# A change to a kernel

A Trainium2 kernel in raw Bass. Each change is traced through the code before it is run; then its result is given, and at the end why.

## The inputs

From the reference program:

~~~python
D_MODEL = 1024
BATCH = 1
SEQ = 256
DEPTH = 2
N_HEADS = 16
HEAD_DIM = D_MODEL // N_HEADS
ROPE_THETA = 10000.0
NORM_EPS = 1e-6
PLE_DIM = 256
N_MIXERS = 2
N_MOBA_LAYERS = (DEPTH + 1) // 2
N_NSA_LAYERS = DEPTH // 2
NEG_INF = -1e30
FORCE_SCORE = 1e30
MOBA_BLOCK = 256
MOBA_TOPK = 3
MOBA_Q_CHUNK = 16
MOBA_IN = 4 * D_MODEL
NSA_KV_GROUPS = 4
NSA_HEADS_PER_GROUP = N_HEADS // NSA_KV_GROUPS
NSA_KV_DIM = NSA_KV_GROUPS * HEAD_DIM
NSA_N_BRANCH = 3
CMP_LEN = 32
CMP_STRIDE = 16
CMP_HIDDEN = 4 * HEAD_DIM
SEL_BLOCK = 64
SEL_TOPN = 16
WINDOW = 512
NSA_Q_CHUNK = 64
NSA_IN = D_MODEL + 2 * NSA_N_BRANCH * NSA_KV_DIM + NSA_N_BRANCH * N_HEADS + D_MODEL
DEPTH_2 = 1
CHUNK = 64
MIX_WIDTH = D_MODEL
LRU_WIDTH = MIX_WIDTH // 2
LRU_BLOCKS = 8
LRU_BLOCK = LRU_WIDTH // LRU_BLOCKS
CONV_WIDTH = 4
LRU_C = 8.0
ATT_WIDTH = MIX_WIDTH - LRU_WIDTH
ATT_HEADS = 8
ATT_HEAD_DIM = ATT_WIDTH // ATT_HEADS
LEFT_CHUNKS = 8
BAND_CHUNKS = LEFT_CHUNKS + 1
REL_CLIP = 128
MEM_LEN = 256
def setup_inputs(seed=0):
    out = dict(first_inputs(seed))
    for name, value in second_inputs(seed + 1).items():
        if name != "x":
            out[name + "_2"] = value
    return out
def setup_inputs(seed=0):
    import zlib
    import numpy as np
    out = dict(_drawn_inputs(seed))
    spreads = {}
    factors = {'norm_gain': 6.655,
     'moba_q_gain': 8.0,
     'moba_k_gain': 8.0,
     'nsa_q_gain': 8.0,
     'nsa_k_gain': 8.0,
     'ple_gate_gain': 64.0,
     'gate_a_b_2': 64.0,
     'gate_x_b_2': 64.0,
     'norm_grp_a_2': 30.632,
     'norm_grp_b_2': 32.336,
     'norm_cross_2': 8.0,
     'norm_mem_2': 8.0,
     'norm_ffn_2': 28.376,
     'norm_final_2': 7.966,
     'norm_mix_2': 8.0,
     'conv_b_2': 8.0,
     'expert_u_2': 2.77}
    for name, (base, spread) in spreads.items():
        noise = np.random.default_rng([zlib.crc32(name.encode()), seed]).standard_normal(out[name].shape)
        drawn = base * np.exp(spread * noise) if base else spread * noise
        out[name] = __import__('jax').numpy.asarray(drawn.astype(out[name].dtype))
    for name, factor in factors.items():
        out[name] = (out[name] * factor).astype(out[name].dtype)
    return out
~~~

## The kernel

This version passes the check below. Parts that the changes do not touch are left out, as marked.

~~~python
import numpy as np
import concourse.bass as bass
from concourse import mybir
from contextlib import ExitStack
FP32 = mybir.dt.float32
F32R = mybir.dt.float32r
U32 = mybir.dt.uint32
ALU = mybir.AluOpType
ACT = mybir.ActivationFunctionType
AX = mybir.AxisListType
P = 128
T = 256
TT = T // P
D = 1024
KT = D // P
CW = 512
HEADS, HD = 16, 64
GROUPS = 4
EPS = 1e-6
# ... lines 20 to 22 left out
RING = 4
# ... lines 24 to 29 left out
MEM_HEADS, MEM_HD = 4, 256
# ... lines 31 to 34 left out
def first_of(name):
    return STREAM.index(name)
TAKER = ["V" if s in ("moba_out", "nsa_out", "mix_out", "mem_o") else "-" if s == "cmp" else "A" for s in STREAM]
def taken_before(c, who):
    return 2 * sum(1 for s in TAKER[:max(c, 0)] if s == who)
def columns(**widths):
    at, out = 0, {}
# ... lines 42 to 45 left out
KEEP, NKEEP = columns(ident=128, iota=128, iota16=16)
TAB, NTAB = columns(cos=2 * 64, sin=2 * 64, cmp_cos=64, cmp_sin=64, causal=256, zeros=256,
                    cmp_mask=2 * 4 * 128, chunk_mask=256, half=2)
NORMS = ["norm0", "ple_gain0", "norm1", "ple_gain1", "mix", "grp", "mem", "cross", "ffn"]
SML, NSML = columns(**{n: 8 for n in NORMS}, moba_q=64, moba_k=64, nsa_q=64, nsa_k1=64, nsa_k2=64, nsa_k0=64,
                    conv_w=16, conv_b=4, gate_a_b=4, gate_x_b=4, lam=4, pe=32, pT=2 * 2 * 256)
FRT, NFRT = columns(bias=8 * 256, wp=2 * 2048, w2=256, glw=8 * 48, bd=2 * 4 * 128)
def build(nc, x_d, mem_d, keep_d, tab_d, sml_d, frt_d, final_d, w_d, sk_d, ex_d, out_d):
    ctx = ExitStack()
    with ctx:
        def sb(name, shape, dt=FP32):
            return ctx.enter_context(nc.sbuf_tensor(name, shape, dt))
        def sem(name):
            return ctx.enter_context(nc.semaphore(name))
# ... lines 60 to 68 left out
        gact = sb("gact", [P, 2, T])
# ... lines 70 to 77 left out
        R = arena[:, base:base + 8192]
        rows = R.rearrange("p (t n) -> p t n", t=TT)
        QT = arena[:, base + 8192:base + 10240].rearrange("p (b t) -> p b t", t=T)
        KTb = arena[:, base + 10240:base + 12288].rearrange("p (b t) -> p b t", t=T)
        OR = arena[:, base + 12288:base + 14336].rearrange("p (t n) -> p t n", t=TT)
        S = arena[:, base + 14336:base + 16384]
        at_tab = base + 16384
        tab = arena[:, at_tab:at_tab + NTAB]
        sml = arena[:, at_tab + NTAB:at_tab + NTAB + NSML]
        frt = arena[:, at_tab + NTAB + NSML:at_tab + NTAB + NSML + NFRT]
# ... lines 88 to 93 left out
        def sm(name):
            return tb(name, SML, sml)
# ... lines 96 to 99 left out
        cosT = tb("cos").rearrange("p (t d) -> p t d", t=TT)
        sinT = tb("sin").rearrange("p (t d) -> p t d", t=TT)
        cmp_mask = tb("cmp_mask").rearrange("p (t g n) -> p t g n", t=TT, g=GROUPS)
        pT = sm("pT").rearrange("p (l k t) -> p l k t", l=2, k=2)
# ... lines 104 to 108 left out
        ss, var, root, rinv, tmp = (sc8[:, 16 * i:16 * i + 16] for i in range(5))
        mx = sc8[:, 80:84]
        sums = sc8[:, 84:96]
        rsum = sc8[:, 192:196]
        x_scale = sc8[:, 196:198]
        x_scale2 = sc8[:, 198:200]
        gl = sc8[:, 96:192].rearrange("p (t n) -> p t n", t=TT)
# ... lines 116 to 121 stand in the diff
        sk_loaded, final_loaded = sem("sk_loaded"), sem("final_loaded")
        hi_ready, lo_ready = sem("hi_ready"), sem("lo_ready")
        hThi_ready = sem("hThi_ready")
        hTlo_pool, hTlo_dve = sem("hTlo_pool"), sem("hTlo_dve")
        ftlo_pool, ftlo_dve = sem("ftlo_pool"), sem("ftlo_dve")
        uhi_ready, ulo_ready, vhi_ready, vlo_ready, ghi_ready, glo_ready = (
            sem(n) for n in ("uhi_ready", "ulo_ready", "vhi_ready", "vlo_ready", "ghi_ready", "glo_ready"))
        hotA, hotG, hotB, x_kept = sem("hotA"), sem("hotG"), sem("hotB"), sem("x_kept")
        ex_loaded = [sem(f"ex_loaded{i}") for i in range(XRING)]
        proj_done, takenA, takenV = sem("proj_done"), sem("takenA"), sem("takenV")
        rows_ready, tr_done, tr_taken = sem("rows_ready"), sem("tr_done"), sem("tr_taken")
        ss_ready, var_ready, root_ready = sem("ss_ready"), sem("var_ready"), sem("root_ready")
        scale_ready = sem("scale_ready")
        s_done, m_ready, p_ready, pt_done, pt_ready, o_done, o_taken = (
            sem(n) for n in ("s_done", "m_ready", "p_ready", "pt_done", "pt_ready", "o_done", "o_taken"))
        ple_done, ple_taken = sem("ple_done"), sem("ple_taken")
# ... lines 138 to 144 stand in the diff
        bias_ready = sem("bias_ready")
        sc_done, top_ready, g_exp = sem("sc_done"), sem("top_ready"), sem("g_exp")
        hot_ready, wt_done, wt_taken = sem("hot_ready"), sem("wt_done"), sem("wt_taken")
        a_done, a_gelu, g_ready, v_done = sem("a_done"), sem("a_gelu"), sem("g_ready"), sem("v_done")
        out_ready, out_stored = sem("out_ready"), sem("out_stored")
        vchain, achain = sem("vchain"), sem("achain")
        block = ctx.enter_context(nc.Block())
        odd_moba = [rows[:, b // 4, 256 * (b % 4):256 * (b % 4) + T] for b in range(8)]
        odd_nsa = [rows[:, b // 2, 1024 + 256 * (b % 2):1024 + 256 * (b % 2) + T] for b in range(4)]
        odd_nsa.append(rows[:, 0, 1536:1536 + T])
# ... lines 155 to 198 left out
        def groups_mem():
            for h0 in range(0, MEM_HEADS, 2):
                for t in range(TT):
                    jobs = [dict(q=[QT[:, 2 * h + k, P * t:P * t + P] for k in range(2)],
                                 k=[KTb[:, 2 * h + k, :] for k in range(2)], nk=T, mask=tb("zeros"),
                                 scale=MEM_HD ** -0.5,
# ... lines 205 to 208 left out
        for groups in (groups_moba, groups_nsa, groups_chunk, groups_mem):
            FIRST_JOB.append(n_jobs)
            PHASES.append([])
            for g in groups():
                for slot, j in enumerate(g["jobs"]):
# ... lines 214 to 216 left out
        def sum_of(j):
            at = 4 * (j["number"] % 3) + j["slot"]
            return sums[:, at:at + 1]
        def destinations(c):
# ... lines 221 to 226 stand in the diff
            if s == "mix_in":
                if i == 4:
                    return [vmix[:, t, :] for t in range(TT)]
                if i == 0:
# ... lines 231 to 235 left out
            if s in ("mem_k", "mem_q", "query"):
                dst = {"mem_k": KTb, "mem_q": QT, "query": QP}[s]
                return [dst[:, 4 * i + 2 * j:4 * i + 2 * j + 2, :] for j in range(2)]
# ... lines 239 to 244 stand in the diff
        xc = R[:, 1056:2080].rearrange("p (b t) -> p b t", b=4)
        gg = R[:, 2080:3104].rearrange("p (b t) -> p b t", b=4)
        ri = R[:, 3104:5152].rearrange("p (g b t) -> p g b t", g=2, b=4)
        la = R[:, 5152:6176].rearrange("p (b t) -> p b t", b=4)
        lb = R[:, 6176:7200].rearrange("p (b t) -> p b t", b=4)
        iota4 = tb("iota", KEEP, keep).unsqueeze(1).to_broadcast([P, 4, P])
# ... lines 251 to 255 left out
        V16 = tab[:, 0:512].rearrange("p (t b n) -> p t b n", t=TT, b=16)
        I16u = tab[:, 512:1024].bitcast(U32).rearrange("p (t b n) -> p t b n", t=TT, b=16)
        I16 = tab[:, 1024:1536].rearrange("p (t b n) -> p t b n", t=TT, b=16)
        TS = S[:, 768:896].rearrange("p (h n) -> p h n", h=PH)
        POS = S[:, 896:1024].bitcast(U32).rearrange("p (h n) -> p h n", h=PH)
# ... lines 261 to 270 left out
        twice = QT.rearrange("p b t -> p (b t)").rearrange("p (t n) -> p t n", t=TT)
        cmp_rows = KTb[:, 5, :]
        def tr_rows(src, out, gain):
            for t in range(TT):
                for h in range(2):
                    yield dict(blocks=[src[:, t, P * (4 * h + b):P * (4 * h + b) + P] for b in range(4)],
                               at=(slice(None), slice(4 * h, 4 * h + 4), slice(P * t, P * t + P)),
                               out=out[:, 4 * h:4 * h + 4, P * t:P * t + P],
                               gain=None if gain is None else sm(gain)[:, 4 * h:4 * h + 4], rows=t + 1)
# ... lines 280 to 329 left out
        def tr_base(name):
            i = NAMES.index(name)
            return sum(len(g) for _, g, _ in TR[:i]), sum(r for _, _, r in TR[:i])
        def tr_all(name):
            return tr_base(name)[0] + len(TR[NAMES.index(name)][1])
        final = arena[:, 0:D]
        @block.sync
        def _(sp_):
            sp_.dma_start(x, x_d).then_inc(x_loaded, 16)
            sp_.dma_start(keep[:, :], keep_d).then_inc(tab_loaded, 16)
            sp_.dma_start(sml, sml_d).then_inc(tab_loaded, 16)
            def load(u):
                if u >= RING:
                    sp_.wait_ge(lo_ready, u - RING + 1)
# ... lines 344 to 352 stand in the diff
                    sp_.dma_start(OR, mem_d).then_inc(mem_loaded, 16)
                if u == 2 * first_of("query"):
                    sp_.wait_ge(o_done, FIRST_JOB[3] + len(PHASES[3]))
                    sp_.dma_start(subk.rearrange("p b n -> p (b n)"), sk_d).then_inc(sk_loaded, 16)
                load(u)
            sp_.wait_ge(wt_done, T // 4)
            for i in range(XRING):
                sp_.dma_start(xslots[i], ex_d[i]).then_inc(ex_loaded[i], 16)
            ex_rounds = ex_d[2:].rearrange("(g j) p n -> j g p n", j=XBODY)
            for i in range(XRING, 2 + XBODY):
                sp_.wait_ge(vlo_ready, i - XRING + 1)
                sp_.dma_start(xslots[i % XRING], ex_d[i]).then_inc(ex_loaded[i % XRING], 16)
            with sp_.Fori(1, (N_KEYS - 2) // XBODY) as g:
                for j in range(XBODY):
                    sp_.wait_ge(vlo_ready, g * XBODY + (2 + j - XRING + 1))
                    sp_.dma_start(xslots[(2 + j) % XRING], ex_rounds[j, bass.ds(g, 1)].rearrange("o p n -> (o p) n"))\
                       .then_inc(ex_loaded[(2 + j) % XRING], 16)
            sp_.wait_ge(a_done, N_KEYS)
            sp_.wait_ge(g_ready, N_KEYS)
            sp_.dma_start(final, final_d).then_inc(final_loaded, 16)
            sp_.wait_ge(out_ready, 1)
            sp_.dma_start(out_d, x).then_inc(out_stored, 16)
            sp_.wait_ge(out_stored, 16)
# ... lines 376 to 382 left out
        def _(pe):
            mm = nc.tensor.matmul
            def transposes(name):
                groups, signals = tr_base(name)
                for i, g in enumerate(TR[NAMES.index(name)][1]):
                    n = groups + i
                    pe.wait_ge(rows_ready, signals + g["rows"])
# ... lines 390 to 401 left out
            def project(c):
                if c >= 2:
                    if taken_before(c - 1, "A"):
                        pe.wait_ge(takenA, taken_before(c - 1, "A"))
                    if taken_before(c - 1, "V"):
                        pe.wait_ge(takenV, taken_before(c - 1, "V"))
                for half in range(2):
# ... lines 409 to 414 left out
                    for i, j in order:
# ... lines 416 to 422 left out
                        for k in range(KT):
                            first, final = i == 0 and k == 0, i == 2 and k == KT - 1
                            if c in ACROSS:
                                last = mm(bank[2 * (c % 2) + half][:, T * j:T * j + T], w[:, k, P * j:P * j + P],
                                          h[:, k, :], start=first, stop=final)
                            else:
                                last = mm(bank[2 * (c % 2) + j][:, UC * half:UC * half + UC],
# ... lines 430 to 434 left out
                    project(c)
            def activations(name):
                pe.wait_ge(hThi_ready, parts_all(name))
# ... lines 438 to 444 stand in the diff
                        n = 4 * layer + 2 * half + t
                        if n >= 2:
                            pe.wait_ge(ple_taken, n - 1)
                        for k in range(2):
                            last = mm(bank[6 + t][:, :], pT[:, layer, k, P * t:P * t + P],
                                      wp[:, layer, k, CW * half:CW * half + CW], start=(k == 0), stop=(k == 1))
                        last.then_inc(ple_done, 1)
            def attention(phase):
                jobs, n0 = PHASES[phase], FIRST_JOB[phase]
                for i in range(len(jobs) + 3):
                    if i < len(jobs):
# ... lines 456 to 458 left out
                        for k in range(len(j["q"])):
                            last = mm(bank[6 + n % 2][:, 0:j["nk"]], j["q"][k], j["k"][k], start=(k == 0),
                                      stop=(k == len(j["q"]) - 1))
                        last.then_inc(s_done, 1)
                    if 0 <= i - 2 < len(jobs):
                        j, n = jobs[i - 2], n0 + i - 2
                        pe.wait_ge(p_ready, n + 1)
                        for b in range(j["nk"] // P):
                            last = nc.tensor.transpose(bank[4 + n % 2][:, P * b:P * b + P],
                                                       Psb[n % 3][:, P * b:P * b + P], ident)
                        last.then_inc(pt_done, 1)
                    if i >= 3:
# ... lines 471 to 476 left out
                        for b in range(nb):
                            last = mm(bank[2 + j["number"] % 2][:, dv * j["slot"]:dv * (j["slot"] + 1)], PTsb[n % 2][:, b, :], j["v"][b], start=(b == 0),
                                      stop=(b == nb - 1))
                        last.then_inc(o_done, 1)
            pe.wait_ge(tab_loaded, 32)
# ... lines 482 to 487 stand in the diff
            pe.wait_ge(takenA, taken_before(first_of("moba_out"), "A"))
            attention(0)
            transposes("moba_o")
# ... lines 491 to 498 left out
            for t in range(TT):
                for k in range(KT):
                    last = mm(bank[6][:, 48 * t:48 * t + 48], hT[:, k, P * t:P * t + P], glw[:, k, :],
                              start=(k == 0), stop=(k == KT - 1))
            last.then_inc(gl_done, 1)
            c = first_of("nsa_in")
# ... lines 505 to 519 stand in the diff
                for half in range(2):
                    u = 2 * (first_of("cmp") + v) + half
                    pe.wait_ge(hi_ready, u + 1)
                    pe.wait_ge(lo_ready, u + 1)
                    wh, wl = (w[:, half, :].rearrange("p (a n) -> p a n", a=8) for w in (whi, wlo))
                    for i, (f, w) in enumerate(((FThi, wh), (FThi, wl), (FTlo, wh))):
                        if i == 2:
                            pe.wait_ge((ftlo_pool, ftlo_dve)[half], v + 1)
                        for a in range(8):
                            last = mm(bank[6 + v][:, 0:256], f[:, 8 * half + a, :], w[:, a, :],
                                      start=(half == 0 and a == 0 and i == 0), stop=(half == 1 and a == 7 and i == 2))
                    last.then_inc(proj_done, 1)
                transposes(("nsa_q", "nsa_k")[v])
# ... lines 533 to 544 left out
            pe.wait_ge(cmp_ready, 1)
# ... lines 546 to 568 left out
            pe.wait_ge(takenA, taken_before(first_of("mix_out"), "A"))
# ... lines 570 to 581 left out
            pe.wait_ge(takenA, taken_before(first_of("mem_o"), "A"))
# ... lines 583 to 589 left out
            for q in range(5):
                if q < 4:
                    project(first_of("query") + q)
                if q > 0:
                    pe.wait_ge(takenA, taken_before(first_of("query") + q, "A"))
# ... lines 595 to 624 left out
            def out_tile(j, final):
                for t in range(TT):
                    for h in range(2):
                        at = slice(D + CW * h, D + CW * h + CW)
# ... lines 629 to 647 left out
        def _(pool):
            G = nc.gpsimd
            before = {2 * first_of(chunk) + (2 if first_of(chunk) else 1): stage for stage, chunk in SPLIT.items()}
            for u in range(2 * NCHUNK):
                if u in before:
                    n0 = parts_before(before[u])
                    for i, g in enumerate(TR[NAMES.index(before[u])][1][:2]):
                        pool.wait_ge(hThi_ready, n0 + i + 1)
                        G.tensor_tensor(hTlo[g["at"]], hT[g["at"]], hThi[g["at"]], ALU.subtract).then_inc(hTlo_pool, 1)
# ... lines 657 to 661 left out
                G.tensor_tensor(wlo[:, u % 2, :], slots[u % RING], whi[:, u % 2, :], ALU.subtract).then_inc(lo_ready, 1)
# ... lines 663 to 675 left out
        def _(act):
            A = nc.scalar.activation
            count = [0, 0, 0]
            def step(ins):
                count[0] += 1
                ins.then_inc(achain, 1)
                act.wait_ge(achain, count[0])
            def roots(n):
                count[1] += 1
                act.wait_ge(var_ready, count[1])
                A(root[:, 0:n], var[:, 0:n], ACT.Sqrt).then_inc(root_ready, 1)
# ... lines 687 to 694 left out
            def split():
# ... lines 696 to 699 left out
                act.wait_ge(w_loaded[u % RING], 16 * (u // RING + 1))
                if u >= 2:
                    act.wait_ge(proj_done, u - 1)
                A(whi[:, u % 2, :], slots[u % RING], ACT.Copy).then_inc(hi_ready, 1)
# ... lines 704 to 706 left out
            def take(c, func=ACT.Copy, scale=1.0):
                if c not in ACROSS:
                    split_on(c)
                for j, dst in enumerate(destinations(c)):
                    if c in ACROSS:
# ... lines 712 to 717 stand in the diff
                        A(dst, src, func, scale=half_of[:, 0:1])
                        A(QT[:, 4 + 2 * j:6 + 2 * j, :], src, func, scale=half_of[:, 1:2]).then_inc(takenA, 1)
                    else:
                        A(dst, src, func, scale=scale if isinstance(scale, float) else scale[:, j:j + 1]).then_inc(takenA, 1)
            def take_all(name, func=ACT.Copy, scale=1.0):
                for c in range(first_of(name), first_of(name) + STREAM.count(name)):
                    take(c, func, scale)
            def attention(phase):
                jobs, n0 = PHASES[phase], FIRST_JOB[phase]
                for i in range(len(jobs) + 2):
                    if i < len(jobs):
# ... lines 729 to 732 left out
                        A(Psb[n % 3][:, 0:j["nk"]], Msb[n % 2][:, 0:j["nk"]], ACT.Exp, bias=mx[:, n % 4:n % 4 + 1],
                          scale=-1.0, accum_out=sum_of(j)).then_inc(p_ready, 1)
                    if i >= 2:
# ... lines 736 to 739 left out
                        A(PTsb[n % 2][:, 0:j["nk"] // P, :],
                          bank[4 + n % 2][:, 0:j["nk"]].rearrange("p (b q) -> p b q", q=P), ACT.Copy).then_inc(pt_ready, 1)
            act.wait_ge(x_loaded, 16)
            squares(x, D, scratch=OR[:, 0])
            split()
            split()
            roots(2)
# ... lines 747 to 754 stand in the diff
            attention(0)
            for c in range(2):
                split_on(first_of("moba_out") + c)
            act.wait_ge(takenV, taken_before(first_of("ple0"), "V"))
            squares(x, D, scratch=OR[:, 0])
            roots(2)
# ... lines 761 to 764 left out
            roots(2)
            act.wait_ge(scale_ready, 3)
            act.wait_ge(gl_done, 1)
            for t in range(TT):
                last = A(gl[:, t, :], bank[6][:, 48 * t:48 * t + 48], ACT.Exp, scale=x_scale2[:, t:t + 1])
# ... lines 770 to 777 stand in the diff
                A(hid[v], bank[6 + v][:, 0:256], ACT.Gelu_apprx_tanh).then_inc(hid_gelu, 1)
            for v in range(2):
                act.wait_ge(hidT_done, v + 1)
                A(hidT[v], bank[6 + v][:, 256:512], ACT.Copy).then_inc(hidT_ready, 1)
            roots(1)
            act.wait_ge(takenA, taken_before(first_of("cmp"), "A"))
            act.wait_ge(tr_done, tr_all("nsa_k"))
            A(rows[:, :, 0:1024], rows[:, :, 2560:3584], ACT.Tanh, scale=0.5).then_inc(z_ready, 1)
# ... lines 786 to 788 left out
            act.wait_ge(takenV, taken_before(first_of("ple1"), "V"))
            squares(x, D, scratch=OR[:, 0])
            roots(2)
# ... lines 792 to 795 left out
            act.wait_ge(lam_v, 1)
            A(sp[:, 1, :], sp[:, 0, :], ACT.Exp, scale=-1.0).then_inc(lam_a, 1)
            act.wait_ge(lam_v, 2)
# ... lines 799 to 805 stand in the diff
            for g in range(2):
                act.wait_ge(ri_done, g + 1)
                for b in range(4):
                    last = A(ri[:, g, b, :], bank[6 + b // 2][:, T * (b % 2):T * (b % 2) + T], ACT.Exp, scale=-1.0,
# ... lines 810 to 826 left out
            act.wait_ge(takenV, taken_before(first_of("mem_k"), "V"))
# ... lines 828 to 835 left out
            act.wait_ge(takenV, taken_before(first_of("query"), "V"))
# ... lines 837 to 853 left out
            def gate_row(r, gate):
                A(onehot[:, r, 0, 3, :], onehot[:, r, 0, 3, :], ACT.Copy, scale=gate).then_inc(hotG, 1)
            def w_out(r, to):
                A(to, bank[6 + r % 2][:, :].rearrange("p (t n) -> p t n", t=4), ACT.Copy).then_inc(wt_taken, 1)
# ... lines 858 to 874 left out
            def gelu(i):
                A(gact[:, i % 2, :], bank[4 + i % 2][:, 0:T], ACT.Gelu_apprx_tanh).then_inc(a_gelu, 1)
            def hi_v(i):
                A(whi[:, i % 2, D:2 * D], xslots[i % XRING][:, D:2 * D], ACT.Copy).then_inc(vhi_ready, 1)
            def hi_g(i):
                A(ghi[:, i % 2, :], gact[:, i % 2, :], ACT.Copy).then_inc(ghi_ready, 1)
# ... lines 881 to 903 left out
        def _(dve):
            V = nc.vector
            count = [0, 0]
            def step(ins):
                count[0] += 1
                ins.then_inc(vchain, 1)
                dve.wait_ge(vchain, count[0])
            def rsqrt(n, inv):
                count[1] += 1
                V.tensor_scalar(var[:, 0:n], ss[:, 0:n], inv, EPS, ALU.mult, ALU.add).then_inc(var_ready, 1)
# ... lines 914 to 920 left out
            def row_norm(src, dst, width, parts, signal=rows_ready):
# ... lines 922 to 924 left out
                for t in range(TT):
                    for q in range(parts):
                        at = slice(width * q, width * q + width)
# ... lines 928 to 936 left out
            def take_transposed(name):
                n0 = tr_base(name)[0]
                for i, g in enumerate(TR[NAMES.index(name)][1]):
# ... lines 940 to 942 left out
                    src = bank[4 + n % 2][:, 0:P * nb].rearrange("p (b q) -> p b q", b=nb)
                    if "odd" in g:
                        V.tensor_scalar(g["out"], src, half_of[:, 0:1], None, ALU.mult)
                        if len(g["odd"].shape) == 4:
                            src = src.rearrange("p (a b) q -> p a b q", a=2)
                        V.tensor_scalar(g["odd"], src, half_of[:, 1:2], None, ALU.mult).then_inc(tr_taken, 1)
                    elif g["gain"] is None:
                        V.tensor_copy(g["out"], src).then_inc(tr_taken, 1)
# ... lines 951 to 953 left out
                    if name in SPLIT:
                        dve.wait_ge(tr_taken, n + 1)
                        V.tensor_copy(hThi[g["at"]], hT[g["at"]]).then_inc(hThi_ready, 1)
                dve.wait_ge(tr_taken, tr_all(name))
                if name in SPLIT:
                    dve.wait_ge(hThi_ready, parts_all(name))
                    for g in TR[NAMES.index(name)][1][2:]:
                        V.tensor_tensor(hTlo[g["at"]], hT[g["at"]], hThi[g["at"]], ALU.subtract).then_inc(hTlo_dve, 1)
            def head_norm_rope(seg, n, gain, cos, sin, last_signal=None):
                k = n * HD
                step(V.tensor_tensor(S[:, 0:k].rearrange("p (h d) -> p h d", h=n), seg, seg, ALU.mult))
                step(V.tensor_reduce(ss[:, 0:n], S[:, 0:k].rearrange("p (h d) -> p h d", h=n), AX.X, ALU.add))
                V.tensor_tensor(cosg, cos, gain, ALU.mult)
                V.tensor_tensor(sing[:, 0:32], sin[:, 0:32], gain[:, 32:64], ALU.mult)
                step(V.tensor_tensor(sing[:, 32:64], sin[:, 32:64], gain[:, 0:32], ALU.mult))
                rsqrt(n, 1.0 / HD)
                step(V.tensor_tensor(seg, seg, rinv[:, 0:n].unsqueeze(2).to_broadcast([P, n, HD]), ALU.mult))
                a = S[:, 0:k].rearrange("p (h d) -> p h d", h=n)
                b = S[:, 1024:1024 + k].rearrange("p (h d) -> p h d", h=n)
                V.tensor_tensor(a, seg, cosg.unsqueeze(1).to_broadcast([P, n, HD]), ALU.mult)
                V.tensor_tensor(b[:, :, 0:32], seg[:, :, 32:64], sing[:, 0:32].unsqueeze(1).to_broadcast([P, n, 32]), ALU.mult)
                step(V.tensor_tensor(b[:, :, 32:64], seg[:, :, 0:32], sing[:, 32:64].unsqueeze(1).to_broadcast([P, n, 32]), ALU.mult))
                last = V.tensor_tensor(seg, a, b, ALU.add)
                if last_signal is None:
# ... lines 978 to 983 stand in the diff
                    if not (0 <= i < len(jobs) and jobs[i]["ends"]):
                        return None
                    j = jobs[i]
                    k, dv, at = len(j["group"]["jobs"]), j["v"][0].shape[-1], 4 * (j["number"] % 3)
                    return (j, j["group"]["gates"], rsum[:, 0:k], sums[:, at:at + k],
                            bank[2 + j["number"] % 2][:, 0:k * dv].rearrange("p (j d) -> p j d", j=k),
                            gact[:, 0, 0:min(k * dv, T)].rearrange("p (j d) -> p j d", j=k))
# ... lines 991 to 993 left out
                for i in range(len(jobs) + 4):
# ... lines 995 to 1008 left out
                    if i < len(jobs):
# ... lines 1010 to 1014 left out
                        V.tensor_tensor_reduce(out=Msb[n % 2][:, 0:j["nk"]], in0=bank[6 + n % 2][:, 0:j["nk"]],
                                               in1=j["mask"], scale=-j["scale"], scalar=1e29 * j["scale"],
                                               op0=ALU.add, op1=ALU.min, accum_out=mx[:, c:c + 1]).then_inc(m_ready, 1)
# ... lines 1018 to 1022 left out
                    if second:
                        j, gates, factor, total, o, weighted = second
                        dve.wait_ge(o_done, n0 + i - 2)
                        V.tensor_tensor(j["group"]["out"] if gates is None else weighted, o,
                                        factor.unsqueeze(2).to_broadcast(list(o.shape)), ALU.mult).then_inc(o_taken, 1)
# ... lines 1028 to 1033 left out
            def silu_gate(layer, zcol, at):
# ... lines 1035 to 1037 left out
                for t in range(TT):
                    step(V.scalar_tensor_tensor(th[:, t], th[:, t], 1.0, z[:, t], ALU.add, ALU.mult))
                    V.scalar_tensor_tensor(OR[:, t, :], OR[:, t, :], 0.5, th[:, t], ALU.mult, ALU.mult).then_inc(rows_ready, 1)
            def add_to_x(name):
                for i in range(2):
                    c = first_of(name) + i
                    for t in range(TT):
                        dve.wait_ge(proj_done, 2 * c + 2)
                        at = slice(CW * i, CW * i + CW)
                        V.tensor_tensor(x[:, t, at], x[:, t, at], bank[2 * (c % 2) + t][:, :], ALU.add).then_inc(takenV, 1)
                dve.wait_ge(takenV, taken_before(first_of(name) + 2, "V"))
            def ple(layer):
                c0 = first_of(f"ple{layer}")
                for half in range(2):
                    for t in range(TT):
                        dve.wait_ge(ple_done, 4 * layer + 2 * half + t + 1)
                        dve.wait_ge(takenA, taken_before(c0 + half, "A") + t + 1)
                        g = rows[:, t, CW * half:CW * half + CW]
                        at = slice(CW * half, CW * half + CW)
                        step(V.scalar_tensor_tensor(g, g, 1.0, bank[6 + t][:, :], ALU.add, ALU.mult))
                        V.scalar_tensor_tensor(x[:, t, at], g, 0.5, x[:, t, at], ALU.mult, ALU.add).then_inc(ple_taken, 1)
                dve.wait_ge(ple_taken, 4 * layer + 4)
            dve.wait_ge(x_loaded, 16)
            dve.wait_ge(tab_loaded, 32)
# ... lines 1062 to 1074 stand in the diff
            silu_gate(0, 3072, 1024)
            take_transposed("moba_o")
            add_to_x("moba_out")
            dve.sem_inc(rows_ready, 2)
# ... lines 1079 to 1081 left out
            dve.sem_inc(rows_ready, 2)
            take_transposed("norm1")
            row_scale(-1.0)
            dve.wait_ge(gl_exp, 1)
            step(V.tensor_scalar(gl[:, :, :], gl[:, :, :], 1.0, None, ALU.add))
# ... lines 1087 to 1125 stand in the diff
                dve.wait_ge(proj_done, 2 * (first_of("cmp") + v))
                V.tensor_copy(FThi, FT[v]).then_inc(ft_ready, 1)
                dve.wait_ge(ft_ready, v + 1)
                V.tensor_tensor(FTlo[:, 8:16], FT[v][:, 8:16], FThi[:, 8:16], ALU.subtract).then_inc(ftlo_dve, 1)
# ... lines 1130 to 1132 left out
                take_transposed(("nsa_q", "nsa_k")[v])
            for v in range(2):
                dve.wait_ge(cmp_done, v + 1)
                step(V.tensor_copy(cmp_rows[:, HD * v:HD * v + HD], bank[6 + v][:, 0:HD]))
            head_norm_rope(cmp_rows[:, 0:HD].unsqueeze(1), 1, sm("nsa_k0"), tb("cmp_cos"), tb("cmp_sin"))
            step(V.tensor_copy(cmp_rows[:, 128:256].rearrange("p (b d) -> p b d", b=2),
                               cmp_rows[:, 0:HD].unsqueeze(1).to_broadcast([P, 2, HD])))
            dve.sem_inc(cmp_ready, 1)
            dve.sem_inc(rows_ready, 1)
# ... lines 1142 to 1146 left out
            dve.sem_inc(rows_ready, 2)
# ... lines 1148 to 1150 left out
            lam = sm("lam")
# ... lines 1152 to 1154 left out
            V.tensor_scalar(sp[:, 2, :], sp[:, 1, :], 1.0, None, ALU.add).then_inc(lam_v, 1)
            dve.wait_ge(lam_v, 2)
            step(V.tensor_scalar(sp[:, 0, :], sp[:, 2, :], -1.0, None, ALU.add))
            step(V.tensor_tensor(sp[:, 0, :], sp[:, 1, :], sp[:, 0, :], ALU.subtract))
            step(V.reciprocal(tmp[:, 0:4], sp[:, 2, :]))
            step(V.tensor_tensor(sp[:, 0, :], sp[:, 0, :], tmp[:, 0:4], ALU.mult))
            dve.wait_ge(lam_a, 2)
            step(V.tensor_tensor(sp[:, 0, :], sp[:, 0, :], sp[:, 3, :], ALU.add))
            step(V.tensor_scalar(tmp[:, 0:4], lam, -1.0, 0.0, ALU.mult, ALU.max))
            step(V.tensor_tensor(sp[:, 0, :], sp[:, 0, :], tmp[:, 0:4], ALU.add))
            step(V.tensor_scalar(sp[:, 1, :], sp[:, 0, :], 4.0, None, ALU.mult))
# ... lines 1166 to 1171 stand in the diff
            dve.wait_ge(bias_ready, 1)
            take_transposed("mix")
            step(V.memset(xpad[:, :, 0:3], 0.0))
            c = first_of("mix_in")
            dve.wait_ge(takenA, taken_before(c + 1, "A"))
            cw = sm("conv_w").rearrange("p (b j) -> p b j", b=4)
            for b in range(4):
                last = V.tensor_scalar(xc[:, b, :], xpad[:, b, 3:259], cw[:, b, 3:4], sm("conv_b")[:, b:b + 1], ALU.mult, ALU.add)
            step(last)
            for j in range(3):
                for b in range(4):
                    last = V.scalar_tensor_tensor(xc[:, b, :], xpad[:, b, j:j + T], cw[:, b, j:j + 1], xc[:, b, :],
                                                  ALU.mult, ALU.add)
# ... lines 1185 to 1205 left out
            dve.wait_ge(takenA, taken_before(c + 2, "A"))
            V.tensor_tensor(la, lb, gg, ALU.mult).then_inc(rows_ready, 1)
            take_transposed("y")
            attention(2)
            dve.sem_inc(y_ready, 1)
# ... lines 1211 to 1218 left out
            dve.sem_inc(rows_ready, 2)
# ... lines 1220 to 1245 left out
            for t in range(TT):
# ... lines 1247 to 1252 left out
                V.tensor_tensor(E, TS, TS[:, :, 0:1].to_broadcast([P, PH, 16]), ALU.subtract).then_inc(top_ready, 1)
# ... lines 1254 to 1269 left out
                V.tensor_tensor(SEL[:, 2, :].rearrange("p (h n) -> p h n", h=PH), E,
                                rinv[:, 0:8].unsqueeze(2).to_broadcast([P, PH, 16]), ALU.mult).then_inc(rows_ready, 1)
# ... lines 1272 to 1288 left out
            def finish_tile(i, ge, weights):
                ge(a_gelu, i + 1)
                V.tensor_tensor(gact[:, i % 2, :], gact[:, i % 2, :], weights, ALU.mult).then_inc(g_ready, 1)
# ... lines 1292 to 1295 left out
                V.tensor_tensor(glo[:, i % 2, :], gact[:, i % 2, :], ghi[:, i % 2, :], ALU.subtract).then_inc(glo_ready, 1)
# ... lines 1297 to 1319 left out
def constant_tables():
    tab, kept = np.zeros((P, NTAB), np.float32), np.zeros((P, NKEEP), np.float32)
    def put(name, a):
        to, at = (kept, KEEP[name]) if name in KEEP else (tab, TAB[name])
# ... lines 1324 to 1353 left out
def kernel(**inputs):
# ... lines 1355 to 1359 left out
    def chunk(w):
# ... lines 1361 to 1382 left out
    for name, g in dict(moba_q=f["moba_q_gain"][0], moba_k=f["moba_k_gain"][0], nsa_q=f["nsa_q_gain"][0],
                        nsa_k1=f["nsa_k_gain"][0, 1], nsa_k2=f["nsa_k_gain"][0, 2],
# ... lines 1385 to 1392 left out
    frt = np.zeros((P, NFRT), np.float32)
# ... lines 1394 to 1401 left out
    for g, name in enumerate(("gate_a_w_2", "gate_x_w_2")):
        for b in range(8):
            lo = 64 * (b % 2)
# ... lines 1405 to 1408 left out
    tab, kept = constant_tables()
# ... lines 1410 to 1419 left out
~~~

## The check

Each version is built for the chip and then run in the instruction-level simulator with its race detector on. The run must end, and the outputs must be finite and agree with the reference within bounds. A version can fail by a data race, a semaphore race, a deadlock, NaN or inf, wrong values, a read of memory that it has not written, or a refusal by the build. The simulator fills memory that was never written with NaN and refuses most reads of bytes that still belong to an earlier tile.

## Change 1, to the kernel above

~~~diff
--- before.py
+++ after.py
@@ -116,6 +116,8 @@
         sp = gact[:, 1, 128:152].rearrange("p (a b) -> p a b", b=4)
         cosg = gact[:, 0, 0:64]
         sing = gact[:, 0, 64:128]
+        turn_tab = [gact[:, i, :].rearrange("p (t d) -> p t d", t=TT) for i in range(2)]
+        sq = [S[:, 1024 * i:1024 * i + 1024].rearrange("p (t n) -> p t n", t=TT) for i in range(2)]
         bank = [ctx.enter_context(nc.psum_tensor(f"bank{i}", [P, 512], FP32)) for i in range(8)]
         w_loaded = [sem(f"w_loaded{i}") for i in range(RING)]
         x_loaded, tab_loaded, frt_loaded, mem_loaded = sem("x_loaded"), sem("tab_loaded"), sem("frt_loaded"), sem("mem_loaded")
@@ -138,7 +140,8 @@
         z_ready, gl_done, gl_exp = sem("z_ready"), sem("gl_done"), sem("gl_exp")
         ft_ready, hid_gelu, hidT_done, hidT_ready, cmp_done = (
             sem(n) for n in ("ft_ready", "hid_gelu", "hidT_done", "hidT_ready", "cmp_done"))
-        kv_rows_ready, cmp_ready = sem("kv_rows_ready"), sem("cmp_ready")
+        cmp_ready = sem("cmp_ready")
+        sq_ready, roped, turn_loaded = sem("sq_ready"), sem("roped"), sem("turn_loaded")
         dup_done, dup_taken = sem("dup_done"), sem("dup_taken")
         lam_a, lam_v, xc_ready, ri_done, ri_exp, u_ready, t_ready, y_ready = (
             sem(n) for n in ("lam_a", "lam_v", "xc_ready", "ri_done", "ri_exp", "u_ready", "t_ready", "y_ready"))
@@ -221,6 +224,8 @@
             s, i = STREAM[c], c - first_of(STREAM[c])
             if s in ("moba_in", "nsa_in"):
                 at = [0, 512, 1024, 1536, 2048, 2560, 3072, 3584][i]
+                if s == "nsa_in" and i == 0:
+                    return [twice[:, t, :].rearrange("p (g b d) -> p g b d", b=2, d=HD) for t in range(TT)]
                 if s == "nsa_in" and i < 3:
                     at = [1024, 0, 512][i]
                 return [rows[:, t, at:at + CW] for t in range(TT)]
@@ -239,6 +244,10 @@
             if s in ("ple0", "ple1"):
                 return [rows[:, t, CW * i:CW * i + CW] for t in range(TT)]
             raise ValueError(s)
+        ROPED = [first_of("moba_in") + i for i in range(4)] + [first_of("nsa_in") + i for i in range(1, 5)]
+        ROPE_COLS = [512] * 6 + [256] * 2
+        ROPE_GAIN = ["moba_q"] * 2 + ["moba_k"] * 2 + ["nsa_q"] * 2 + ["nsa_k1", "nsa_k2"]
+        ROPE_SMALL = [bank[6]] * 4 + [bank[7]] * 4
         ACROSS = {c for c in range(NCHUNK) if STREAM[c] in ("mem_k", "mem_q", "query")
                   or (STREAM[c] == "mix_in" and c - first_of("mix_in") < 4)}
         xpad = R[:, 0:4 * 260].rearrange("p (b t) -> p b t", b=4)
@@ -344,9 +353,10 @@
                 sp_.dma_start(slots[u % RING], w_d[u]).then_inc(w_loaded[u % RING], 16)
             for u in range(RING):
                 load(u)
-            sp_.dma_start(tab, tab_d).then_inc(frt_loaded, 16)
-            sp_.dma_start(frt, frt_d).then_inc(frt_loaded, 16)
+            sp_.dma_start(tab, tab_d).then_inc(turn_loaded, 16)
             for u in range(RING, 2 * NCHUNK):
+                if u == RING + 4:
+                    sp_.dma_start(frt, frt_d).then_inc(frt_loaded, 16)
                 if u == 2 * first_of("mem_k"):
                     sp_.wait_ge(tr_done, tr_all("grp"))
                     sp_.wait_ge(y_ready, 1)
@@ -438,7 +448,7 @@
                 stage[0] = name
             def ple(layer):
                 if layer == 0:
-                    pe.wait_ge(frt_loaded, 32)
+                    pe.wait_ge(frt_loaded, 16)
                 for half in range(2):
                     project(first_of(f"ple{layer}") + half)
                     for t in range(TT):
@@ -482,6 +492,7 @@
             transposes("norm0")
             activations("norm0")
             project_all("moba_in")
+            pe.wait_ge(roped, 4)
             transposes("moba_q")
             transposes("moba_k")
             pe.wait_ge(tr_taken, tr_all("moba_k"))
@@ -505,15 +516,15 @@
             for i in range(7):
                 project(c + i)
                 if 1 <= i < 5:
-                    pe.wait_ge(kv_rows_ready, 2)
+                    pe.wait_ge(takenA, taken_before(c + 1, "A"))
                     pe.wait_ge(gl_exp, 1)
+                    if i > 1:
+                        pe.wait_ge(dup_taken, 4 * (i - 1))
                     for n in (2 * i - 2, 2 * i - 1):
-                        if n >= 2:
-                            pe.wait_ge(dup_taken, 2 * (n - 1))
                         for t in range(TT):
-                            last = nc.tensor.transpose(bank[6 + n % 2][:, P * t:P * t + P],
+                            last = nc.tensor.transpose(bank[6][:, T * (n % 2) + P * t:T * (n % 2) + P * t + P],
                                                        twice[:, t, P * n:P * n + P], ident)
-                        last.then_inc(dup_done, 1)
+                    last.then_inc(dup_done, 1)
             pe.wait_ge(dup_taken, 2 * 2 * GROUPS)
             for v in range(2):
                 pe.wait_ge(ft_ready, v + 1)
@@ -712,6 +723,14 @@
                         split()
                     act.wait_ge(proj_done, 2 * c + (j + 1 if c in ACROSS else 2))
                     src = bank[2 * (c % 2) + j][:, :]
+                    if c in ROPED:
+                        n = ROPED.index(c)
+                        if n >= 2 and j == 0:
+                            act.wait_ge(roped, n - 1)
+                        A(sq[n % 2][:, j, 0:ROPE_COLS[n]], src[:, 0:ROPE_COLS[n]], ACT.Square,
+                          scale=scale[:, j:j + 1]).then_inc(sq_ready, 1)
+                    if c == first_of("nsa_in"):
+                        src = src.rearrange("p (g d) -> p g d", d=HD).unsqueeze(2).to_broadcast([P, 8, 2, HD])
                     if c in ACROSS:
                         src = src.rearrange("p (b t) -> p b t", b=2)
                     if c == first_of("mix_in") + 3:
@@ -747,8 +766,6 @@
             act.wait_ge(scale_ready, 1)
             for c in range(8):
                 take(c, scale=x_scale)
-                if 2 <= c < 6:
-                    roots(HEADS)
             act.wait_ge(takenA, taken_before(first_of("moba_out"), "A"))
             act.wait_ge(tr_done, tr_all("moba_k"))
             A(rows[:, :, 1024:2048], rows[:, :, 3072:4096], ACT.Tanh, scale=0.5).then_inc(z_ready, 1)
@@ -770,8 +787,6 @@
             last.then_inc(gl_exp, 1)
             for i in range(7):
                 take(first_of("nsa_in") + i, scale=x_scale)
-                for n in {2: [HEADS], 3: [HEADS], 4: [GROUPS, GROUPS], 5: [GROUPS, GROUPS]}.get(i, []):
-                    roots(n)
             for v in range(2):
                 split_on(first_of("cmp") + v)
                 act.wait_ge(proj_done, 2 * (first_of("cmp") + v + 1))
@@ -799,7 +814,7 @@
             A(sp[:, 3, :], sp[:, 2, :], ACT.Ln).then_inc(lam_a, 1)
             roots(2)
             c = first_of("mix_in")
-            act.wait_ge(frt_loaded, 32)
+            act.wait_ge(turn_loaded, 16)
             take(c)
             take(c + 1, ACT.Gelu_apprx_tanh)
             act.wait_ge(lam_v, 3)
@@ -978,6 +993,49 @@
                     step(last)
                 else:
                     last.then_inc(last_signal, 1)
+            def turn_tables(n):
+                g, to = ROPE_SMALL[n][:, 64:128], turn_tab[n // 2 % 2 if n < 6 else n % 2]
+                step(V.tensor_copy(g, sm(ROPE_GAIN[n])))
+                V.tensor_tensor(to[:, :, 0:64], cosT, g.unsqueeze(1).to_broadcast([P, TT, 64]), ALU.mult)
+                V.tensor_tensor(to[:, :, 64:96], sinT[:, :, 0:32], g[:, 32:64].unsqueeze(1).to_broadcast([P, TT, 32]), ALU.mult)
+                step(V.tensor_tensor(to[:, :, 96:128], sinT[:, :, 32:64], g[:, 0:32].unsqueeze(1).to_broadcast([P, TT, 32]),
+                                     ALU.mult))
+            def rope_chunk(n, at):
+                c, heads = ROPED[n], ROPE_COLS[n] // HD
+                k, y = TT * heads, ROPE_SMALL[n][:, 0:TT * heads]
+                to = turn_tab[n // 2 % 2 if n < 6 else n % 2]
+                seg = rows[:, :, at:at + HD * heads].rearrange("p t (h d) -> p t h d", d=HD)
+                a = sq[n % 2][:, :, 0:HD * heads].rearrange("p t (h d) -> p t h d", d=HD)
+                turned = [bank[4 + t][:, 0:HD * heads].rearrange("p (h d) -> p h d", d=HD) for t in range(TT)]
+                dve.wait_ge(sq_ready, TT * (n + 1))
+                step(V.tensor_reduce(ss[:, 0:k].rearrange("p (t h) -> p t h", t=TT), a, AX.X, ALU.add))
+                step(V.tensor_scalar(var[:, 0:k], ss[:, 0:k], 1.0 / HD, EPS, ALU.mult, ALU.add))
+                step(V.tensor_scalar(root[:, 0:k].bitcast(U32), var[:, 0:k].bitcast(U32), 1, None, ALU.logical_shift_right))
+                V.tensor_scalar(y.bitcast(U32), root[:, 0:k].bitcast(U32), -1.0, float(0x5f3759df), ALU.mult, ALU.add)
+                step(V.tensor_scalar(var[:, 0:k], var[:, 0:k], -0.5, None, ALU.mult))
+                for i in range(3):
+                    step(V.tensor_tensor(tmp[:, 0:k], var[:, 0:k], y, ALU.mult))
+                    step(V.tensor_tensor(tmp[:, 0:k], tmp[:, 0:k], y, ALU.mult))
+                    step(V.scalar_tensor_tensor(y, tmp[:, 0:k], 1.5, y, ALU.add, ALU.mult))
+                dve.wait_ge(takenA, taken_before(c + 1, "A"))
+                for t in range(TT):
+                    last = V.tensor_tensor(turned[t], seg[:, t], y[:, heads * t:heads * t + heads].unsqueeze(2)
+                                           .to_broadcast([P, heads, HD]), ALU.mult)
+                step(last)
+                for t in range(TT):
+                    last = V.tensor_tensor(a[:, t], turned[t], to[:, t, 0:64].unsqueeze(1).to_broadcast([P, heads, HD]), ALU.mult)
+                step(last)
+                for t in range(TT):
+                    for lo, at_ in ((0, 96), (32, 64)):
+                        last = V.tensor_tensor(turned[t][:, :, lo:lo + 32], turned[t][:, :, lo:lo + 32],
+                                               to[:, t, at_:at_ + 32].unsqueeze(1).to_broadcast([P, heads, 32]), ALU.mult)
+                step(last)
+                for t in range(TT):
+                    for lo in (0, 32):
+                        last = V.tensor_tensor(seg[:, t, :, lo:lo + 32], a[:, t, :, lo:lo + 32],
+                                               turned[t][:, :, 32 - lo:64 - lo], ALU.add)
+                last.then_inc(roped, 1)
+                dve.wait_ge(roped, n + 1)
             def attention(phase):
                 jobs, n0 = PHASES[phase], FIRST_JOB[phase]
                 def ended(i):
@@ -1062,13 +1120,13 @@
             dve.sem_inc(rows_ready, 2)
             take_transposed("norm0")
             row_scale(1.0)
-            dve.wait_ge(frt_loaded, 32)
-            for s, gain in enumerate(("moba_q", "moba_k")):
-                for t in range(TT):
-                    dve.wait_ge(takenA, 4 * (s + 1))
-                    seg = rows[:, t, 1024 * s:1024 * s + 1024].rearrange("p (h d) -> p h d", h=HEADS)
-                    head_norm_rope(seg, HEADS, sm(gain), cosT[:, t, :], sinT[:, t, :])
-                    dve.sem_inc(rows_ready, 1)
+            dve.wait_ge(turn_loaded, 16)
+            for n in range(4):
+                if n % 2 == 0:
+                    turn_tables(n)
+                rope_chunk(n, 512 * n)
+                if n % 2 == 1:
+                    dve.sem_inc(rows_ready, 2)
             take_transposed("moba_q")
             take_transposed("moba_k")
             attention(0)
@@ -1087,39 +1145,22 @@
             step(V.reciprocal(gl[:, :, :], gl[:, :, :]))
             for v in range(2):
                 V.memset(FT[v], 0.0)
-            def rope(at, n, gain, chunk, t):
-                dve.wait_ge(takenA, taken_before(first_of("nsa_in") + chunk + 1, "A"))
-                seg = rows[:, t, at:at + HD * n].rearrange("p (h d) -> p h d", h=n)
-                head_norm_rope(seg, n, sm(gain), cosT[:, t, :], sinT[:, t, :])
             def blocks(n):
                 v, g = n // GROUPS, n % GROUPS
                 pe_tab = sm("pe")[:, 16 * v:16 * v + 16]
-                dve.wait_ge(dup_done, n + 1)
+                dve.wait_ge(dup_done, n // 2 + 1)
                 for b in range(2):
                     lo = slice(HD * b, HD * b + HD)
-                    full = bank[6 + n % 2][lo, b:b + 1]
+                    full = bank[6][lo, T * (n % 2) + b:T * (n % 2) + b + 1]
                     src = bass.AP(full.tensor, full.offset, [full.ap[0], [2, 16], [CMP_STRIDE, NCMP]])
                     V.tensor_tensor(FT[v][lo, :, 32 * g:32 * g + NCMP], src,
                                     pe_tab[lo, :].unsqueeze(2).to_broadcast([HD, 16, NCMP]), ALU.add).then_inc(dup_taken, 1)
-            dve.wait_ge(takenA, taken_before(first_of("nsa_in") + 1, "A"))
-            for t in range(TT):
-                V.tensor_copy(twice[:, t, :].rearrange("p (g b d) -> p g b d", b=2, d=HD),
-                              rows[:, t, 1024:1536].rearrange("p (g d) -> p g d", d=HD).unsqueeze(2).to_broadcast([P, 8, 2, HD])).then_inc(kv_rows_ready, 1)
-            dve.wait_ge(kv_rows_ready, 2)
-            blocks(0)
-            blocks(1)
-            rope(0, HEADS, "nsa_q", 2, 0)
-            blocks(2)
-            blocks(3)
-            rope(0, HEADS, "nsa_q", 2, 1)
-            blocks(4)
-            blocks(5)
-            rope(1536, GROUPS, "nsa_k1", 3, 0)
-            rope(1536, GROUPS, "nsa_k1", 3, 1)
-            blocks(6)
-            blocks(7)
-            rope(2048, GROUPS, "nsa_k2", 4, 0)
-            rope(2048, GROUPS, "nsa_k2", 4, 1)
+            for n, at in ((4, 0), (5, 512), (6, 1536), (7, 2048)):
+                if n != 5:
+                    turn_tables(n)
+                blocks(2 * n - 8)
+                blocks(2 * n - 7)
+                rope_chunk(n, at)
             dve.sem_inc(rows_ready, 2)
             dve.wait_ge(dup_taken, 2 * 2 * GROUPS)
             for v in range(2):
@@ -1166,6 +1207,7 @@
             V.tensor_scalar(sp[:, 4, :], sm("gate_a_b"), -1.0, None, ALU.mult)
             V.tensor_scalar(sp[:, 5, :], sm("gate_x_b"), -1.0, None, ALU.mult).then_inc(lam_v, 1)
             row_norm(x, OR, D, 1)
+            dve.wait_ge(frt_loaded, 16)
             last = V.scalar_tensor_tensor(bias, bias, 1.0 / SCALE, tb("chunk_mask").unsqueeze(1).to_broadcast([P, 8, 256]),
                                           ALU.mult, ALU.add)
             last.then_inc(bias_ready, 1)
~~~

### Trace

1. Hunks in diff order.
 - Views: `turn_tab` over `gact` (2 x [P, 2, 128]) and `sq` over `S` (2 x [P, 2, 512]).
 - Semaphores: `kv_rows_ready` goes; `sq_ready`, `roped` and `turn_loaded` come.
 - `destinations`: nsa_in chunk 0 goes to `twice` (in QT).
 - The ROPE lists name eight chunks, and `bank[6]`/`bank[7]` as small scratch.
 - SP: tab signals `turn_loaded`; frt moves to u == 8 and signals `frt_loaded` alone.
 - PE: `frt_loaded` 16 in ple, `roped` 4 before moba_q, and duplicates in pairs in bank 6.
 - ACT: a Square into `sq` per roped chunk, a broadcast source for nsa_in 0, ten `roots` removed, `turn_loaded` before mix_in.
 - DVE: `turn_tables` and `rope_chunk` replace `head_norm_rope` for q and k, `blocks` is re-indexed, and a `frt_loaded` wait precedes bias.

2. Loads. Does any wait now ask for a value never reached? `frt_loaded` gets 16 in total, and the printed waits are 16 in PE `ple` and 16 in DVE before `bias`. The old 32 on ACT and on DVE became `turn_loaded` 16, which the tab DMA alone raises. PE's later frt operands `glw`, w2 and `bd` follow PE's own wait in `ple(0)`. ACT at mix_in needs `half_of`, from tab. `turn_tables` reads `cosT` and `sinT` from tab after `dve.wait_ge(turn_loaded, 16)`, and the gains from `sml`, covered by `tab_loaded` 32. The frt DMA is queued after loads 4 to 7, which wait only on `lo_ready` 1 to 4, early moba work. This closes.

3. Removed roots. Do the counts still pair? The old moba part had four `rsqrt` calls (2 gains x 2 t) and ACT four `roots(HEADS)`. The old nsa part had two calls for q and four for k; ACT had 1+1+2+2 = 6. Both sides lose ten. `roots(1)` still meets the compressed-key `head_norm_rope`, and `var_ready` rises only in `rsqrt`; `rope_chunk` uses `step`, hence `vchain`. Pairing holds.

4. `sq` reuse. For n = 0 and 1 ACT writes `sq[0]` and `sq[1]` without waiting for `roped`. For n = 2, `act.wait_ge(roped, 1)` follows rope 0, the previous user of `sq[0]`. For n = 7, `roped` 6 follows rope 5, the user of `sq[1]`. For n = 4, `roped` 3 is long past, but could attention(0) still use S? nsa_in takes come after `scale_ready` 3 and a projection, both downstream of attention(0), moba_out and norm1. The old nsa ropes used all 2048 columns of S between `blocks`, so FT is not there. `sq_ready` reaches 2(n+1) after both halves of chunk n; DVE waits for exactly that.

5. Arithmetic of `rope_chunk`, first trip: heads = 8, k = 16, which fills the 16-wide `ss`, `var`, `root`, `tmp`. Square with `scale[:, j:j+1]` gives the square of the same scaled value that the next copy stores. The reduce is t-major, and `y[:, heads * t:...]` uses the same order. The seed shifts the bits of var right by one, then forms magic minus that in fp32: rounding near 2^30 costs about 64 units of a 2^23 mantissa, harmless as a seed. With `var` = -0.5 v, y becomes (1.5 - 0.5 v y^2) y, three times; a seed error under 4% falls below fp32 precision. The shift's immediate is integer 1 on a U32 view; the Trainium skill says logical shifts are exact on the 32-bit lane, with the immediate a raw pattern. How the builder encodes the 1 is not printed, a small residual doubt.

6. Rotation. `to[64:96]` = sin[0:32] gain[32:64]; `to[96:128]` = sin[32:64] gain[0:32]. The loop multiplies turned[0:32] by 96:128 and turned[32:64] by 64:96. The sum adds turned[32:64] to a[0:32] and turned[0:32] to a[32:64]. Old `b[0:32]` = seg[32:64] sing[0:32] and the mirror: identical.

7. Does any DVE instruction take two PSUM inputs, where the PSUM page says the second reads as zeros? `turn_tables`: cosT or sinT (SBUF) with g (PSUM). Newton: var with y, tmp with y, tmp with y. Normalise: seg with y. The products pair `turned` with `to`, and the final add pairs a (SBUF) with turned. Never two. All PSUM outputs are 4-byte. The unsignalled y write precedes a stepped DVE instruction, so the wait at that step comes before y is read, one DVE instruction later on a strict FIFO. Every dependent stage has a `step` before it.

8. PSUM banks in moba. `turned` fills banks 4 and 5, small scratch sits in bank 6. Projections use 0 to 3. Could transposes("moba_q") enter bank 4 during rope 2, as `rows_ready` for q rises after n = 1? `pe.wait_ge(roped, 4)` stands before them. Attention's bank 6 follows on PE. norm0's transposes were consumed by DVE itself.

9. PSUM banks in nsa. Small scratch is bank 7, last used by ple matmuls that DVE consumed. Banks 4 and 5 were last used by norm1. The next PE writes to 4, 5 and 7 follow `ft_ready`, after all ropes. Bank 6 held gl; the pair's first write waits `gl_exp` 1.

10. Duplicates. i = 1 writes n = 0, 1 into bank 6 columns 0:256 and 256:512, `dup_done` 1. i = 2 waits `dup_taken` 4; blocks 0 and 1 give two each. i = 4 waits 12, from blocks 0 to 5. DVE waits `n // 2 + 1`: 1, 1, 2, 2, up to 4. The final wait of 16 is met. The furthest read is column 256 + 1 + 30 + 16*14 = 511, inside the bank.

11. `twice` by ACT. Eight groups x 2 x 64 = 1024 columns per t, matching the source broadcast [P, 8, 2, HD]. QT was attention(0)'s q; ACT writes after `proj_done` for nsa_in, later on PE than those reads. PE waits `taken_before(c + 1, "A")` in place of `kv_rows_ready`. No printed code reads projected keys in rows 1024:1536 afterwards; `odd_nsa` writes there itself.

12. Is there a cycle? ACT at nsa chunk 3 (n = 6) waits `roped` 5, meaning rope 4. That needs blocks 0 and 1, PE's first pair, which follows project(c+1), and chunk 1 taken. ACT at chunk 4 waits rope 5, which needs the second pair after project(c+2); PE got its weights there before take of chunk 2 could finish. DVE's blocks 6 and 7 need the pair at i = 4, which waits `dup_taken` 12, from blocks 4 and 5, issued before rope 6. No cycle. In moba, ACT at n = 2 waits rope 0, which needs chunk 0 only.

13. `turn_tab`: n = 0, 1 use index 0; 2, 3 index 1; 4, 5, 6 index 0; 7 index 1. Rewriting index 0 at n = 6 follows `dve.wait_ge(roped, 6)`. attention's `weighted`, `cosg` and `sp` come at other phases of DVE's program, with ACT's `sp` reads signalled by `lam_v`.

14. Weighing: no fault was found. The riskiest new access is DVE's `turned` scratch in banks 4 and 5, which moba_q's transposes would overwrite; `pe.wait_ge(roped, 4)` closes it. Residual doubt lies with the U32 shift immediate and the four-dimensional ACT operand. The forecast is a pass.

Verdict before the run: it passes the check (chance of passing: 83 in 100).

### Result

The version passed the check. It also gave the right result on a Trainium2 chip.

## Why change 1 passed

A near version failed with a semaphore race:

~~~text
SemaphoreRace: SP (I-68) increments semaphore 106:frt_loaded from 16 to 32 and is not ordered after DVE (I-9077)'s wait for it >= 16, which can be met by SP (I-59) (incremented it to 16) and also by this update: on hardware the wait may pass after either.
~~~

From that version to this one:

~~~diff
--- before.py
+++ after.py
@@ -142,5 +142,5 @@
             sem(n) for n in ("ft_ready", "hid_gelu", "hidT_done", "hidT_ready", "cmp_done"))
         cmp_ready = sem("cmp_ready")
-        sq_ready, roped = sem("sq_ready"), sem("roped")
+        sq_ready, roped, turn_loaded = sem("sq_ready"), sem("roped"), sem("turn_loaded")
         dup_done, dup_taken = sem("dup_done"), sem("dup_taken")
         lam_a, lam_v, xc_ready, ri_done, ri_exp, u_ready, t_ready, y_ready = (
@@ -354,5 +354,5 @@
             for u in range(RING):
                 load(u)
-            sp_.dma_start(tab, tab_d).then_inc(frt_loaded, 16)
+            sp_.dma_start(tab, tab_d).then_inc(turn_loaded, 16)
             for u in range(RING, 2 * NCHUNK):
                 if u == RING + 4:
@@ -449,5 +449,5 @@
             def ple(layer):
                 if layer == 0:
-                    pe.wait_ge(frt_loaded, 32)
+                    pe.wait_ge(frt_loaded, 16)
                 for half in range(2):
                     project(first_of(f"ple{layer}") + half)
@@ -493,4 +493,5 @@
             activations("norm0")
             project_all("moba_in")
+            pe.wait_ge(roped, 4)
             transposes("moba_q")
             transposes("moba_k")
@@ -814,5 +815,5 @@
             roots(2)
             c = first_of("mix_in")
-            act.wait_ge(frt_loaded, 32)
+            act.wait_ge(turn_loaded, 16)
             take(c)
             take(c + 1, ACT.Gelu_apprx_tanh)
@@ -1120,5 +1121,5 @@
             take_transposed("norm0")
             row_scale(1.0)
-            dve.wait_ge(frt_loaded, 16)
+            dve.wait_ge(turn_loaded, 16)
             for n in range(4):
                 if n % 2 == 0:
@@ -1207,4 +1208,5 @@
             V.tensor_scalar(sp[:, 5, :], sm("gate_x_b"), -1.0, None, ALU.mult).then_inc(lam_v, 1)
             row_norm(x, OR, D, 1)
+            dve.wait_ge(frt_loaded, 16)
             last = V.scalar_tensor_tensor(bias, bias, 1.0 / SCALE, tb("chunk_mask").unsqueeze(1).to_broadcast([P, 8, 256]),
                                           ALU.mult, ALU.add)
~~~

The riskiest point is how DVE learns that `tab` has landed, now that `frt` loads later. In this version `sp_.dma_start(tab, tab_d).then_inc(turn_loaded, 16)` is the sole printed increment of `turn_loaded`, and DVE's `dve.wait_ge(turn_loaded, 16)` precedes `turn_tables(0)`. `frt_loaded` is raised only by the `frt` DMA, so the 16 awaited in `ple` and before `bias` has one meaning.

The near version kept both DMAs on `frt_loaded` while DVE waited for 16. The message says that wait can be met by SP I-59 (to 16) and also by I-68 (16 to 32). They are the `tab` and `frt` DMAs, the only two printed increments of `frt_loaded` in that version: the four waits and four loads for u = 4 to 7 account for the eight ids between.

The deciding rule is the message's: where one increment can already meet a wait, any further increment of that semaphore that can also meet it must be ordered after the wait or after the increments that the wait counted; here SP's `frt` DMA was ordered after neither. The Trainium skill's DMA page gives the hardware reason: engines finish independently, so two DMAs in flight on one semaphore can fill a count before the first has landed. No chip run of the near version is shown, so a stale `tab` there is not demonstrated.

The kernel before the change shared `frt_loaded` too, but its printed waits asked for 32, which needs both DMAs complete.

The trace in hindsight. Step 2 decided it: it counts 16 as the total of `frt_loaded` and notes that "the tab DMA alone raises" `turn_loaded`. It asks whether a value is "never reached", though, and not whether two increments could meet one wait, which is what the near version failed on; step 14 does not rank it as the riskiest point. The wait that steps 8 and 14 do name, `pe.wait_ge(roped, 4)`, is also new against the near version, but the message does not concern it. Its recounted numbers hold: loads 4 to 7 wait on `lo_ready` 1 to 4.

The build and the chip result settle the doubts of steps 5 and 14 over the U32 shift immediate and the four-dimensional ACT operand. Step 3 on who raises `var_ready`, step 4 on where `FT` lies and step 11 on attention(0)'s q rest partly on left-out lines.

To carry over. When a change splits or delays one of two DMAs that share a completion semaphore and lowers a wait from the full total to a part, check that no other increment in flight can meet that wait; give each load its own semaphore and re-count every wait on the old one.
